# A change to a kernel

A Trainium2 kernel in Tile for eight cores. Each change is traced through the code before it is run; then its result is given, and at the end why.

## The inputs

From the reference program:

~~~python
D_MODEL = 1024
BATCH = 1
SEQ = 512
DEPTH = 2
GRID_W = 64
CTX_LEN = 256
N_MIXERS = 2
N_ATTN_LAYERS = (DEPTH + 1) // 2
N_SSM_LAYERS = DEPTH // 2
EPS = 1e-6
HEAD_DIM = 64
N_HEADS = D_MODEL // HEAD_DIM
N_KV_HEADS = N_HEADS // 4
Q_PER_KV = N_HEADS // N_KV_HEADS
Q_DIM = N_HEADS * HEAD_DIM
QKV_DIM = (N_HEADS + 2 * N_KV_HEADS) * HEAD_DIM
WINDOW = 128
BLOCK = 128
ROPE_FREQS = HEAD_DIM // 4
ROPE_BASE = 10000.0
D_INNER = 2 * D_MODEL
SSM_HEAD_DIM = 64
SSM_HEADS = D_INNER // SSM_HEAD_DIM
SSM_GROUPS = 8
HEADS_PER_GROUP = SSM_HEADS // SSM_GROUPS
D_STATE = 128
D_CONV = 3
CHUNK = 128
CONV_DIM = D_INNER + 2 * SSM_GROUPS * D_STATE
IN_PROJ_DIM = D_INNER + CONV_DIM + 2 * SSM_HEADS
D_FF = ((8 * D_MODEL // 3 + 255) // 256) * 256
kernel_name = "hybrid_swa_ssd_diffusion_trunk"
F32 = jnp.float32
~~~

The reference program's inputs, by name, type and shape, before any split over the cores:

~~~text
x: bfloat16 [1, 512, 1024]
c: bfloat16 [1, 1024]
ctx: bfloat16 [1, 256, 1024]
c_ctx: bfloat16 [1024]
ada_w: bfloat16 [2, 1024, 6144]
ada_b: bfloat16 [2, 6144]
norm_mix_g: bfloat16 [2, 1024]
norm_ffn_g: bfloat16 [2, 1024]
attn_w_qkv: bfloat16 [1, 1024, 1536]
attn_w_o: bfloat16 [1, 1024, 1024]
attn_sinks: bfloat16 [1, 16]
ssm_w_in: bfloat16 [1, 1024, 6208]
ssm_conv_w: bfloat16 [1, 3, 4096]
ssm_conv_b: bfloat16 [1, 4096]
ssm_dt_bias: bfloat16 [1, 2, 32]
ssm_A_log: bfloat16 [1, 2, 32]
ssm_D: bfloat16 [1, 32]
ssm_norm_g: bfloat16 [1, 2048]
ssm_w_out: bfloat16 [1, 2048, 1024]
ffn_w_gate: bfloat16 [2, 1024, 2816]
ffn_w_up: bfloat16 [2, 1024, 2816]
ffn_w_down: bfloat16 [2, 2816, 1024]
final_norm_g: bfloat16 [1024]
~~~

## The kernel

This version passes the check below. Parts that the changes do not touch are left out, as marked.

~~~python
import numpy as np
import ml_dtypes
from contextlib import ExitStack
from concourse import mybir
import concourse.bass as bass
BF = mybir.dt.bfloat16
F32 = mybir.dt.float32
I32 = mybir.dt.int32
AF = mybir.ActivationFunctionType
OP = mybir.AluOpType
AX = mybir.AxisListType
G8 = [list(range(8))]
ALL = ("core_a", "core_b", "hbm")
EPS = 1e-6
def input_shard_spec():
    return {
        "ada_w": (None, None, ALL),
        "ada_b": (None, ALL),
        "attn_w_o": (None, None, ALL),
        "ssm_w_out": (None, ALL, None),
        "ffn_w_gate": (None, None, ALL),
        "ffn_w_up": (None, None, ALL),
        "ffn_w_down": (None, ALL, None),
    }
def _consts():
    i = np.arange(128)
    a, b = i[:, None], i[None, :]
    parts = {}
    parts["ident"] = np.eye(128)
    parts["le"] = (a <= b) * 1.0
    parts["ge"] = (a >= b) * 1.0
    parts["gt"] = (a > b) * 1.0
    parts["lt"] = (a < b) * 1.0
    parts["nlo"] = np.where(b < a, -1e30, 0.0)
    parts["nhi"] = np.where(b > a, -1e30, 0.0)
    P = np.zeros((128, 128))
    for h in range(2):
        for ax in range(2):
            for f in range(16):
# ... lines 40 to 42 left out
                P[i1, i2] = 1.0
    parts["rot"] = P
    parts["ones"] = np.ones((128, 128))
    t = np.arange(512)
    row, col = t // 64, t % 64
# ... lines 48 to 50 left out
    for h in range(2):
        for ax in range(2):
            pos = (row if ax == 0 else col).astype(np.float32)
            ang = (pos[None, :] * inv[:, None]).astype(np.float32)
            for half in range(2):
                o = h * 64 + ax * 32 + half * 16
                cos[o:o + 16] = np.cos(ang)
                sin[o:o + 16] = np.sin(ang)
    parts["cos"] = cos
    parts["sin"] = sin
    parts["sel"] = (b[:, 0:112] - 48 == a % 16) * 1.0
    parts["m16"] = (a % 16 == b % 16) * 1.0
    off, o = {}, 0
    for k, v in parts.items():
        off[k] = (o, v.shape[1])
        o += v.shape[1]
    return np.concatenate(list(parts.values()), axis=1).astype(ml_dtypes.bfloat16), off
def kernel(tc, ins, outs):
    nc = tc.nc
    V, A, PE, PL, SP = nc.vector, nc.scalar, nc.tensor, nc.gpsimd, nc.sync
    arr, off = _consts()
    cdram = nc.inline_tensor(arr, name="kconsts")
    NC_ = arr.shape[1]
    pid = nc.partition_id()
    ds = bass.ds
    with tc.sbuf_pool(name="sb", bufs=1) as sb, tc.sbuf_pool(name="wk", bufs=2) as wk, \
            tc.psum_pool(name="ps", bufs=8) as ps:
        def pb(shape, dt=F32):
            return ps.tile(shape, dt, name="b", tag="b")
        def mm(out, l, r, start=True, stop=True, sk=False):
            return PE.matmul(out, lhsT=l, rhs=r, start=start, stop=stop, skip_group_check=sk)
        def newton_list(y, x, h, tmp, V=V):
            n = y.shape[-1]
            f = [lambda: V.tensor_scalar(y.bitcast(I32), x.bitcast(I32), 1, None, OP.logical_shift_right),
                 lambda: V.tensor_scalar(y.bitcast(I32), y.bitcast(I32), -1, 0x5F3759DF, OP.mult, OP.add)]
            for _ in range(2):
                for j in range(n):
                    f.append(lambda j=j: V.scalar_tensor_tensor(tmp[:, j:j + 1], y[:, j:j + 1], h[:, j:j + 1], y[:, j:j + 1], OP.mult, OP.mult))
                for j in range(n):
                    f.append(lambda j=j: V.scalar_tensor_tensor(y[:, j:j + 1], tmp[:, j:j + 1], 1.5, y[:, j:j + 1], OP.add, OP.mult))
            return f
        def rsqrt_list(y, x, h, tmp, ss, n, V=V):
            return [lambda: V.tensor_scalar(x, ss, 1.0 / n, EPS, OP.mult, OP.add),
                    lambda: V.tensor_scalar(h, ss, -0.5 / n, -0.5 * EPS, OP.mult, OP.add)] + newton_list(y, x, h, tmp, V)
        class after:
            def __init__(self, *insts):
                self.insts = insts
            def __enter__(self):
                self.es = ExitStack()
                for i in self.insts:
                    self.es.enter_context(tc.issue_after(i.ins))
            def __exit__(self, *a):
                return self.es.__exit__(*a)
        evac_i = [0]
        def evac(out, in_):
            evac_i[0] += 1
            if evac_i[0] % 2:
                A.copy(out, in_)
            else:
                V.tensor_copy(out, in_)
        onesf = sb.tile([128, 128], F32, name="onesf")
        V.memset(onesf[:], 1.0)
        ones1 = sb.tile([128, 2], F32, name="ones1")
        V.memset(ones1[:], 0.0)
        A.activation(ones1[:, 1:2], ones1[:, 0:1], AF.Silu)
        xt = wk.tile([96, 1024], BF, name="xt", tag="junk", bufs=3)
        SP.dma_start(out=xt[0:64, :], in_=ins["x"][0, ds(pid * 64, 64), :])
        SP.dma_start(out=xt[64:96, :], in_=ins["ctx"][0, ds(pid * 32, 32), :])
        c16 = sb.tile([16, 128], BF, name="c16")
        A.dma_start(out=c16[0:8, :], in_=ins["c"][0, :].rearrange("(k p) -> k p", p=128))
        A.dma_start(out=c16[8:16, :], in_=ins["c_ctx"][:].rearrange("(k p) -> k p", p=128))
        idt = sb.tile([128, 128], BF, name="idt")
        A.dma_start(out=idt[:], in_=cdram[:, 0:128])
        cst = sb.tile([128, NC_], BF, name="cst")
        def C(k, n=None):
            o, w = off[k]
            return cst[:, o:o + (n or w)]
        ident = idt[:]
        ada = [wk.tile([128, 8, 768], BF, name=f"ada{l}", tag="hh", bufs=3) for l in range(2)]
        for q in range(2):
            SP.dma_start(out=ada[0][:, 4 * q:4 * q + 4, :], in_=ins["ada_w"][0, 512 * q:512 * q + 512, :].rearrange("(k p) n -> p k n", p=128))
        rows = sb.tile([44, 128], BF, name="rows")
        rows2 = sb.tile([18, 128], BF, name="rows2")
        A.dma_start(out=rows[0:12, :], in_=ins["ada_b"][:, :].rearrange("l (k p) -> (l k) p", p=128))
        A.dma_start(out=rows[12:28, :], in_=ins["norm_mix_g"][:, :].rearrange("l (k p) -> (l k) p", p=128))
        A.dma_start(out=rows[28:44, :], in_=ins["norm_ffn_g"][:, :].rearrange("l (k p) -> (l k) p", p=128))
        cw, cb = ins["ssm_conv_w"], ins["ssm_conv_b"]
        small = sb.tile([128, 32], BF, name="small")
        gfb = sb.tile([64, 256], BF, name="gfb")
        wqkv = ins["attn_w_qkv"][0]
        kp = lambda ap: ap.rearrange("(k p) n -> p k n", p=128)
        kvh = pid // 2
        xo = sb.tile([128, 6, 128], BF, name="xo")
        wq = sb.tile([128, 8, 128], BF, name="wq")
        wv = sb.tile([128, 8, 64], BF, name="wv")
        wkd = sb.tile([128, 8, 128], BF, name="wkd")
        wo = sb.tile([128, 8, 128], BF, name="wo")
        junk = wk.tile([128, 1024], BF, name="junk", tag="junk", bufs=3)
        st = sb.tile([128, 8], F32, name="st")
        A.activation(junk[0:96, :], xt[:], AF.Square, accum_out=st[0:96, 0:1])
        for f in rsqrt_list(st[0:96, 2:3], st[0:96, 1:2], st[0:96, 3:4], st[0:96, 4:5], st[0:96, 0:1], 1024):
            f()
        xh = wk.tile([96, 1024], BF, name="xh", tag="junk", bufs=3)
        V.tensor_scalar(xh[:], xt[:], st[0:96, 2:3], None, OP.mult)
        xg_m = sb.tile([128, 8, 96], BF, name="xg_m")
# ... lines 156 to 159 left out
        xg = wk.tile([128, 8, 768], BF, name="xg", tag="hh", bufs=3)
        def gather(out, msg, stream, pat="R p f -> S p R f"):
            with tc.collective(replica_groups=G8, shared_outs=[out], sems=1, stream=stream) as cc:
                (r,) = cc.sems
                inc = cc.remote_dma_broadcast_einops(out, msg, remote_sem=r, repeat=pat)
                cc.wait_inc(r, inc, acquire=[out])
        def alltoall(out, msg, stream, pat="R p S f -> S p R f"):
            with tc.collective(replica_groups=G8, shared_outs=[out], sems=1, stream=stream) as cc:
                (r,) = cc.sems
                inc = cc.remote_dma_broadcast_einops(out, msg, remote_sem=r, rearrange=pat)
                cc.wait_inc(r, inc, acquire=[out])
        pT = pb([128, 16], BF)
        PE.transpose(pT[:], c16[:], ident[0:16, 0:16])
        scT = sb.tile([128, 16], BF, name="scT")
# ... lines 174 to 176 left out
        cols = sb.tile([128, 44], F32, name="cols")
# ... lines 178 to 180 left out
        def mod_mm(l):
            pm = pb([128, 6, 2])
            for j in range(6):
                for k in range(8):
                    mm(pm[:, j, :], ada[l][:, k, 128 * j:128 * j + 128],
                       scT[:].rearrange("p (s k) -> p k s", k=8)[:, k, :], k == 0, k == 7)
            mo = sb.tile([128, 12], F32, name=f"mo{l}")
            V.tensor_tensor(mo[:].rearrange("p (j s) -> p j s", s=2), pm[:],
                            cols[:, 6 * l:6 * l + 6].unsqueeze(2).to_broadcast([128, 6, 2]), OP.add)
            return mo
        def mod_ag(l, mo):
            mf = sb.tile([128, 8, 12], F32, name=f"mf{l}")
            if l == 0:
                with tc.collective(replica_groups=G8, shared_outs=[xg[:], mf[:]], sems=2, stream="a") as cc:
# ... lines 195 to 198 left out
                    cc.wait_inc(r1, i1, acquire=[mf[:]])
            else:
                gather(mf[:], mo[:], "m")
            mfs.append(mf)
            mods.append(mf[:].rearrange("p r (j s) -> p (r j) s", s=2))
        def mod_own(l):
            mf = mfs[l]
            ow = sb.tile([128, 6, 2], F32, name=f"own{l}")
            V.tensor_copy(ow[:], mf[:].rearrange("p r (j s) -> p (r j s)", s=2).rearrange("p (m d s) -> p m d s", m=6, s=2)[:, :, ds(pid, 1), :].rearrange("p m o s -> p (m o) s"))
            own.append(ow)
        mo0 = mod_mm(0)
        mod_ag(0, mo0)
        mod_own(0)
        def gate(t):
            V.tensor_copy(t, mo0[0:1, 0:1])
# ... lines 214 to 216 left out
        for u in range(2):
            SP.dma_start(out=wkd[:, :, 64 * u:64 * u + 64], in_=kp(wqkv[:, ds(kvh * 64 + 1024, 64)]))
        SP.dma_start(out=small[:, 0:2], in_=ins["attn_sinks"][0, ds(pid * 2, 2)].partition_broadcast(128))
        SP.dma_start(out=wq[:], in_=kp(wqkv[:, ds(pid * 128, 128)]))
        SP.dma_start(out=wv[:], in_=kp(wqkv[:, ds(kvh * 64 + 1280, 64)]))
        SP.dma_start(out=cst[:], in_=cdram[:, :])
        SP.dma_start(out=xo[:, 0:2, :], in_=ins["ctx"][0, :, ds(pid * 128, 128)].rearrange("(t p) d -> p t d", p=128))
        SP.dma_start(out=xo[:, 2:6, :], in_=ins["x"][0, :, ds(pid * 128, 128)].rearrange("(t p) d -> p t d", p=128))
        SP.dma_start(out=wo[:], in_=kp(ins["attn_w_o"][0]))
        for tap in range(3):
            r0 = 0
            if True:
                SP.dma_start(out=rows2[r0 + 4 * tap:r0 + 4 * tap + 2, :], in_=cw[0, tap, ds(pid * 256, 256)].rearrange("(k p) -> k p", p=128))
                SP.dma_start(out=rows2[r0 + 4 * tap + 2:r0 + 4 * tap + 4, :],
                             in_=cw[0, tap, 2048:4096].rearrange("(a c) -> a c", a=2)[:, ds(pid * 128, 128)])
        SP.dma_start(out=rows2[12:14, :], in_=cb[0, ds(pid * 256, 256)].rearrange("(k p) -> k p", p=128))
        SP.dma_start(out=rows2[14:16, :], in_=cb[0, 2048:4096].rearrange("(a c) -> a c", a=2)[:, ds(pid * 128, 128)])
        SP.dma_start(out=rows2[16:18, :], in_=ins["ssm_norm_g"][0, ds(pid * 256, 256)].rearrange("(k p) -> k p", p=128))
        for d in range(2):
            SP.dma_start(out=small[:, 4 + 4 * d:8 + 4 * d], in_=ins["ssm_dt_bias"][0, d, ds(pid * 4, 4)].partition_broadcast(128))
            SP.dma_start(out=small[:, 12 + 4 * d:16 + 4 * d], in_=ins["ssm_A_log"][0, d, ds(pid * 4, 4)].partition_broadcast(128))
        SP.dma_start(out=small[:, 20:24], in_=ins["ssm_D"][0, ds(pid * 4, 4)].partition_broadcast(128))
        for q in range(4):
            SP.dma_start(out=gfb[16 * q:16 * q + 16, :], in_=ins["final_norm_g"][256 * q:256 * q + 256].partition_broadcast(16))
        wg, wu, wd = [], [], []
        def alloc_ffn(l):
            wg.append(wk.tile([128, 8, 352], BF, name=f"wg{l}", tag="wg", bufs=1))
            wu.append(wk.tile([128, 8, 352], BF, name=f"wu{l}", tag="wu", bufs=1))
            wd.append(wk.tile([128, 3, 1024], BF, name=f"wd{l}", tag="wd", bufs=1))
        def load_ffn(l, src=None):
            alloc_ffn(l)
            if src is not None:
                V.tensor_copy(wg[l][0:1, 0, 0:1], src)
                V.tensor_copy(wu[l][0:1, 0, 0:1], src)
                V.tensor_copy(wd[l][0:1, 0, 0:1], src)
            SP.dma_start(out=wg[l][:], in_=kp(ins["ffn_w_gate"][l]))
            SP.dma_start(out=wu[l][:], in_=kp(ins["ffn_w_up"][l]))
            SP.dma_start(out=wd[l][:, 0:2, :], in_=ins["ffn_w_down"][l, 0:256, :].rearrange("(k p) n -> p k n", p=128))
            SP.dma_start(out=wd[l][0:96, 2, :], in_=ins["ffn_w_down"][l, 256:352, :])
        load_ffn(0)
        SP.dma_start(out=ada[1][:], in_=ins["ada_w"][1].rearrange("(k p) n -> p k n", p=128))
        win = ins["ssm_w_in"][0]
        wx = sb.tile([128, 8, 4, 128], BF, name="wx")
        wz = sb.tile([128, 8, 264], BF, name="wz")
        wdt = sb.tile([128, 8, 64], BF, name="wdt")
        wout = sb.tile([128, 2, 1024], BF, name="wout")
        sp_order.__exit__(None, None, None)
        def load_ssm(src):
# ... lines 265 to 274 left out
            SP.dma_start(out=wdt[:], in_=kp(win[:, 6144:6208]))
            SP.dma_start(out=wout[:], in_=ins["ssm_w_out"][0].rearrange("(k p) n -> p k n", p=128))
        gown = sb.tile([128, 4], F32, name="gown")
        V.tensor_copy(gown[:], cols[:, 12:44].rearrange("p (m d) -> p m d", d=8)[:, :, ds(pid, 1)].rearrange("p m o -> p (m o)"))
        Aown = sb.tile([128, 3, 2], F32, name="Aown")
        def aown(i, l, m, g):
            V.tensor_scalar(Aown[:, i, :], own[l][:, m, :], 1.0, gown[:, g:g + 1], OP.add, OP.mult)
        aown(0, 0, 4, 2)
        A0 = sb.tile([128, 8, 2], F32, name="A0")
        V.scalar_tensor_tensor(A0[:], mods[0][:, 8:16, :], 1.0, cols[:, 12:20].unsqueeze(2).to_broadcast([128, 8, 2]), OP.add, OP.mult)
        hT0 = wk.tile([128, 8, 768], BF, name="hT0", tag="hh", bufs=3)
        xgv = xg[:].rearrange("p r (k t) -> p r k t", k=8)
        res = sb.tile([128, 768], F32, name="res0")
        nsink = sb.tile([128, 2], F32, name="nsink")
        sinkf = sb.tile([128, 2], F32, name="sinkf")
        hs = [None]
        def hscale(k, c0, n, t0, tn, si):
            o = hT0[:, k, c0:c0 + n].rearrange("p (r t) -> p r t", r=8)
            i = xgv[:, :, k, t0:t0 + tn]
            if k % 8 in (2, 5, 7):
                A.activation(o, i, AF.Identity, bias=mods[0][:, k, si:si + 1], scale=A0[:, k, si:si + 1])
            else:
                hs[0] = V.tensor_scalar(o, i, A0[:, k, si:si + 1], mods[0][:, k, si:si + 1], OP.mult, OP.add)
        for k in range(8):
# ... lines 299 to 301 left out
        ET = mybir.EngineType
        man = tc.manual_schedule(engines={ET.PE, ET.DVE, ET.Activation})
        man.__enter__()
        qT = sb.tile([128, 768], BF, name="qT")
        kT = sb.tile([128, 768], BF, name="kT")
        vt = sb.tile([128, 6, 65], BF, name="vt")
        def vproj(t):
            p = pb([128, 64])
            for k in range(8):
                mm(p[:], hT0[:, k, 128 * t:128 * t + 128], wv[:, k, :], k == 0, k == 7)
            evac(vt[:, t, 0:64], p[:])
# ... lines 313 to 320 left out
        def proj_x(wt):
            p = pb([128, 512])
            for k in range(8):
                mm(p[:], wt[:, k, :], hT0[:, k, 256:768], k == 0, k == 7)
            raw = wk.tile([128, 512], BF, name="raw", tag="k1", bufs=4)
            A.copy(raw[:], p[:])
            return raw
        def rope(raw, dst):
            p2 = pb([128, 512])
            mm(p2[:], C("rot"), raw[:])
            t1 = wk.tile([128, 512], BF, name="ropet", tag="k1", bufs=4)
            V.tensor_tensor(t1[:], p2[:], C("sin"), OP.mult)
            V.tensor_tensor(raw[:], raw[:], C("cos"), OP.mult)
            V.tensor_tensor(dst[:, 256:768], raw[:], t1[:], OP.add)
        streams = [(0, 256), (256, 256), (512, 256)]
        oTs = [sb.tile([128, n], BF, name=f"oT{i}") for i, (_, n) in enumerate(streams)]
# ... lines 337 to 339 left out
        def attn_tiles(tq):
            kts = [(0, None), (1, None)]
            if tq >= 2:
                n = tq - 2
                for b in (n - 1, n, n + 1):
                    if 0 <= b < 4:
                        kts.append((2 + b, {n - 1: "nlo", n + 1: "nhi"}.get(b)))
            return kts
        flip = {"nlo": "nhi", "nhi": "nlo"}
        def score_all(tq, kts, dm=None):
            tr = dm is not None
            Ss = [pb([128, 4, 128]) for _ in range(2)]
            Sx = pb([128, 2, 128]) if len(kts) > 4 else None
            n4 = min(len(kts), 4)
            def score(o, kt, h, stop):
                ql, kl = qT[hps[h], 128 * tq:128 * tq + 128], kT[hps[h], 128 * kt:128 * kt + 128]
                return mm(o, kl if tr else ql, ql if tr else kl, not tr, stop, tr)
            def mask(o, m, stop):
                return mm(o, ident, C(flip[m] if tr else m), False, stop, tr)
            if tr:
                for h in range(2):
                    mm(Ss[h][:, 0:n4, :], C("ones"), dm[:, h:h + 1, :].to_broadcast([128, n4, 128]), True, False, True)
            for j, (kt, m) in enumerate(kts[:4]):
                last = j == n4 - 1 or not tr
                for h in range(2):
                    lp = score(Ss[h][:, j, :], kt, h, m is None and last)
                if m:
                    for h in range(2):
                        lp = mask(Ss[h][:, j, :], m, last)
            for kt, m in kts[4:]:
                ks, qs = kT[:, 128 * kt:128 * kt + 128], qz[:, :, 128 * (tq - 3):128 * (tq - 3) + 128]
                if tr:
                    mm(Sx[:], C("ones"), dm[:], True, False, True)
                    mm(Sx[:], ks, qs, False, False, True)
                    lp = mm(Sx[:], ident, C(flip[m]).unsqueeze(1).to_broadcast([128, 2, 128]), False, True, True)
                else:
                    for h in range(2):
                        mm(Sx[:, h, :], qs[:, h, :], ks, True, False)
                        lp = mm(Sx[:, h, :], ident, C(m), False, True)
            return Ss, Sx, lp
        def attn_A(tq):
# ... lines 381 to 383 left out
            mx = wk.tile([128, 12], F32, name="mx", tag="mx", bufs=4)
# ... lines 385 to 391 left out
            dm = wk.tile([128, 2, 128], BF, name="dm", tag="dm", bufs=2)
            for h in range(2):
                V.tensor_scalar(dm[:, h, :], ident, nm[:, h:h + 1], 8.0, OP.mult, OP.mult)
            nb = wk.tile([128, 2], BF, name="nb", tag="nb", bufs=2)
# ... lines 396 to 398 left out
        def attn_B(a):
            tq, kts, mx, dm, _, _ = a
            n4 = min(len(kts), 4)
            Ts, Tx, _ = score_all(tq, kts, dm)
            pr = wk.tile([128, 2, 5, 128], BF, name="pr", tag="pr", bufs=4)
            for h in range(2):
                A.activation(pr[:, h, 0:n4, :], Ts[h][:, 0:n4, :], AF.Exp, scale=0.125)
            if Tx is not None:
                A.activation(pr[:, :, 4, :], Tx[:], AF.Exp, scale=0.125)
            es = wk.tile([128, 2], F32, name="es", tag="es", bufs=4)
            A.activation(es[:], mx[:, 6:8], AF.Exp)
            return kts, pr, es
        def attn_P(b):
            kts, pr, es = b
            po = pb([128, 2, 65])
            for h in range(2):
                for j, (kt, _) in enumerate(kts):
                    mm(po[:, h, :], pr[:, h, j, :], vt[:, kt, :], j == 0, j == len(kts) - 1)
            rc = wk.tile([128, 2], F32, name="rc", tag="rc")
            V.tensor_tensor(rc[:], po[:, :, 64], es[:], OP.add)
            V.reciprocal(rc[:], rc[:])
            ob = wk.tile([128, 2, 64], BF, name="ob", tag="ob", bufs=3)
            V.tensor_tensor(ob[:], po[:, :, 0:64], rc[:].unsqueeze(2).to_broadcast([128, 2, 64]), OP.mult)
            return ob
        def attn_O(t, ob):
            si = t // 2
            pT = pb([128, 128], BF)
            PE.transpose(pT[:], ob[:].rearrange("p a b -> p (a b)"), ident)
            V.tensor_copy(oTs[si][:, 128 * (t % 2):128 * (t % 2) + 128], pT[:])
            if t % 2:
                r = wk.tile([128, 8, 256], BF, name="rcvo", tag="rcv", bufs=6)
                gather(r[:], oTs[si][:], si)
                rcv_o.append(r)
        uC = sb.tile([128, 3, 258], BF, name="uC")
        x3 = res[:, 256:768]
        DT = sb.tile([128, 6, 8], F32, name="DT")
        ab = sb.tile([128, 2, 6, 4], BF, name="ab")
        KT = [128, 128, 96]
        SRC = [1, 0, 0]
        x1 = x2 = res
        def axpy(dst, p, g, x):
            V.scalar_tensor_tensor(dst, p, g, x, OP.mult, OP.add)
        def send_a(x, n, ai, s):
            msgf = wk.tile([128, 130], F32, name="nmsg", tag="nmsg", bufs=3)
            sq = wk.tile([128, 256], BF, name="sq", tag="sq")
            A.activation(sq[:, 0:n], x, AF.Square)
            V.tensor_scalar(msgf[:].bitcast(BF)[:, 0:n], x, Aown[:, ai, s:s + 1], None, OP.mult)
            return msgf, sq
        def send_b(ms, n, stream):
            msgf, sq = ms
            nt = n // 128
            p = pb([128, 2])
            for j in range(nt):
                mm(p[:, j:j + 1], sq[:, 128 * j:128 * j + 128], C("ones", 1))
            V.tensor_copy(msgf[:, n // 2:n // 2 + nt], p[:, 0:nt])
            r = wk.tile([128, 8, 130], F32, name="rcvn", tag="rcv", bufs=6)
            gather(r[:, :, 0:n // 2 + nt], msgf[:, 0:n // 2 + nt], stream)
            return r
        class Ops:
            def __init__(self):
                self.todo = []
            def step(self, k=99):
                for f in self.todo[:k]:
                    f()
                del self.todo[:k]
        def recv_chain(r, n):
            nt = n // 128
            o = Ops()
            sm = wk.tile([128, 10], F32, name="nsm", tag="nsm", bufs=4)
            dg = wk.tile([128, 256], F32, name="dg", tag="dg", bufs=3)
            ssv = r[:, :, n // 2:n // 2 + nt].rearrange("p r t -> p t r")
            o.todo.append(lambda: V.tensor_reduce(sm[:, 0:nt], ssv, axis=AX.X, op=OP.add))
            o.todo += rsqrt_list(sm[:, 4:4 + nt], sm[:, 2:2 + nt], sm[:, 8:8 + nt], sm[:, 6:6 + nt], sm[:, 0:nt], 1024)
            for j in range(nt):
                o.todo.append(lambda j=j: V.tensor_scalar(dg[:, 128 * j:128 * j + 128], ident, sm[:, 4 + j:5 + j], None, OP.mult))
            o.sm, o.dg = sm, dg
            return o
        def recv_rb(ch, n):
            p = pb([128, n])
            ch.step()
            mm(p[:], onesf[:], ch.dg[:, 0:n])
            rb = wk.tile([128, 256], F32, name="rb", tag="rb", bufs=3)
            A.copy(rb[:, 0:n], p[:])
            return rb
        def ffn_bias(l, shv, ns):
            pbi = pb([128, 2, 3, ns])
            for gi, wt in enumerate((wg[l], wu[l])):
                for ct in range(3):
                    for k in range(8):
                        mm(pbi[0:KT[ct], gi, ct, :], wt[:, k, 128 * ct:128 * ct + KT[ct]], shv[:, k, 0:ns], k == 0, k == 7)
            fb = sb.tile([128, 2, 3, ns], F32, name=f"fb{l}")
            V.tensor_copy(fb[:, :, 0:2, :], pbi[:, :, 0:2, :])
            V.tensor_copy(fb[0:96, :, 2, :], pbi[0:96, :, 2, :])
            return fb
        def up_mm(l, r, ct, n, mid=None):
            p = pb([128, 2, 256])
            w = KT[ct]
            r16 = r[:].bitcast(BF)
            for gi, wt in enumerate((wg[l], wu[l])):
                for k in range(8):
                    mm(p[0:w, gi, 0:n], wt[:, k, 128 * ct:128 * ct + w], r16[:, k, 0:n], k == 0, k == 7)
                if gi == 0 and mid is not None:
                    mid()
            return p
        def up_ev(p, rb, ct, fb, s, n, act, nx):
            w = KT[ct]
            t = wk.tile([128, 2, 256], F32, name="gu", tag="gu", bufs=2)
            V.tensor_tensor(t[0:w, :, 0:n], p[0:w, :, 0:n], rb[0:w, 0:n].unsqueeze(1).to_broadcast([w, 2, n]), OP.mult)
            nx.step(4)
            sg = wk.tile([128, 256], BF, name="sg", tag="sg", bufs=3)
            A.activation(sg[0:w, 0:n], t[0:w, 0, 0:n], AF.Silu, bias=fb[0:w, 0, ct, s:s + 1])
            V.scalar_tensor_tensor(act[0:w, ct, 0:n], t[0:w, 1, 0:n], fb[0:w, 1, ct, s:s + 1], sg[0:w, 0:n], OP.add, OP.mult)
            nx.step(1)
        def ffn_up(l, r, fb, s, n, ch, mid=None):
            act = wk.tile([128, 3, 256], BF, name="act", tag="act", bufs=3)
            ps_ = [up_mm(l, r, 0, n), up_mm(l, r, 1, n)]
            rb = recv_rb(ch, n)
            ps_.append(up_mm(l, r, 2, n))
            nx = mid() if mid is not None else Ops()
            for ct in range(3):
                up_ev(ps_[ct], rb, ct, fb, s, n, act, nx)
            return (act, nx) if mid is not None else act
        def down0(act, n, stream):
            msg = wk.tile([128, 8, 256], BF, name="amsg", tag="amsg", bufs=2)
            for s2 in range(4):
                p = pb([128, 2, 256])
                for u in range(2):
                    for k in range(3):
                        mm(p[:, u, 0:n], wd[0][0:KT[k], k, 256 * s2 + 128 * u:256 * s2 + 128 * u + 128], act[0:KT[k], k, 0:n], k == 0, k == 2)
                evac(msg[:, 2 * s2:2 * s2 + 2, 0:n], p[:, :, 0:n])
            r = wk.tile([128, 8, 256], BF, name="rcva", tag="rcv", bufs=6)
            alltoall(r[:, :, 0:n], msg[:, :, 0:n], stream)
            return r
        def red0(r, si):
            s0, n = streams[si]
            p = pb([128, n])
            for R in range(8):
                mm(p[:], ident, r[:, R, 0:n], R == 0, R == 7)
            axpy(x2[:, s0:s0 + n], p[:], own[0][:, 5, SRC[si]:SRC[si] + 1], x1[:, s0:s0 + n])
            return send_a(x2[:, s0:s0 + n], n, 1, SRC[si])
        def wo_mm(si):
            s0, n = streams[si]
            p = pb([128, n])
            for R in range(8):
                mm(p[:], wo[:, R, :], rcv_o[si][:, R, :], R == 0, R == 7)
            axpy(x1[:, s0:s0 + n], p[:], own[0][:, 2, SRC[si]:SRC[si] + 1], res[:, s0:s0 + n])
            return send_a(x1[:, s0:s0 + n], n, 0, SRC[si])
        def residual(t0, t1):
            pT = pb([128, t1 - t0, 128], BF)
            for t in range(t0, t1):
                PE.transpose(pT[:, t - t0, :], xo[:, t, :], ident)
            A.copy(res[:, 128 * t0:128 * t1], pT[:].rearrange("p a b -> p (a b)"))
# ... lines 551 to 564 left out
        qz = sb.tile([128, 2, 256], BF, name="qz")
# ... lines 566 to 572 left out
        for t in range(2, 9):
# ... lines 574 to 589 left out
            if t == 3:
                Aneg = sb.tile([128, 8], F32, name="Aneg")
                A.activation(Aneg[:], small[:, 12:20], AF.Exp)
            if t == 5:
                sh0 = sb.tile([128, 8, 2], BF, name="sh0")
# ... lines 595 to 604 left out
        acts = [wk.tile([128, 3, 256], BF, name="act", tag="act", bufs=3) for _ in range(3)]
# ... lines 606 to 608 left out
        def mid1():
            rn1[1] = send_b(a1, 256, 1)
# ... lines 611 to 613 left out
        def mid2():
            rn1[2] = send_b(a2, 256, 2)
# ... lines 616 to 626 left out
        cols2 = sb.tile([128, 18], F32, name="cols2")
        V.tensor_copy(cols2[:], pT[:])
        wsum = sb.tile([128, 4], F32, name="wsum")
        V.tensor_tensor(wsum[:], cols2[:, 0:4], cols2[:, 4:8], OP.add)
        V.tensor_tensor(wsum[:], wsum[:], cols2[:, 8:12], OP.add)
        dtb = sb.tile([128, 8], F32, name="dtb")
        V.tensor_copy(dtb[:], small[:, 4:12])
        V.tensor_scalar(Aneg[:], Aneg[:], -1.0, None, OP.mult)
        Df = sb.tile([128, 4], F32, name="Df")
        V.tensor_copy(Df[:], small[:, 20:24])
        Did = sb.tile([128, 4, 128], BF, name="Did")
        for h in range(4):
            PL.tensor_scalar(Did[:, h, :], ident, Df[:, h:h + 1], None, OP.mult)
        dgw = sb.tile([128, 3, 4, 128], BF, name="dgw")
# ... lines 641 to 652 left out
        dgl = wk.tile([128, 8, 128], BF, name="dgl", tag="junk", bufs=3)
# ... lines 654 to 657 left out
        sh3 = sb.tile([128, 8, 1], BF, name="sh3")
        V.tensor_copy(sh3[:], mods[1][:, 24:32, 0:1])
        sh1 = sb.tile([128, 8, 2], BF, name="sh1")
# ... lines 661 to 667 left out
        def mid3():
            rn2[0] = send_b(a0, 256, 0)
# ... lines 670 to 675 left out
        scr1 = wk.tile([128, 8192], BF, name="scr1", tag="hh", bufs=3)
        scr2 = wk.tile([128, 8192], BF, name="scr2", tag="hh", bufs=3)
        BC = scr1[:, 0:1024].rearrange("p (i t) -> p i t", i=2)
# ... lines 679 to 686 left out
        xdt = sb.tile([128, 6, 8], F32, name="xdt")
        chs, rbs = [None] * 3, [None] * 3
        def dt_mm(si):
            r16 = rn2[si][:].bitcast(BF)
            pd = pb([128, 2, 8])
            for t in range(2):
                for k in range(8):
                    mm(pd[:, t, :], r16[:, k, 128 * t:128 * t + 128], wz[:, k, 256:264], k == 0, k == 7)
            return pd
        def dt_ev(si, pd):
            for t in range(2):
                V.scalar_tensor_tensor(xdt[:, 2 * si + t, :], pd[:, t, :], chs[si].sm[:, 4 + t:5 + t], dtbs[:, SRC[si], :], OP.mult, OP.add)
        def u_mm(si, ti):
            r16 = rn2[si][:].bitcast(BF)
            p = pb([128, 256])
            for k in range(8):
                mm(p[:], wx[:, k, ti, :], r16[:, k, 0:256], k == 0, k == 7)
            return p
        def u_ev(si, ti, p):
            dst = uC[:, ti, 1:257] if si == 0 else uT[:, ti, 256 * si - 255:256 * si + 1]
            V.tensor_tensor(dst, p[:], rbs[si][:], OP.mult)
        def conv_tm(u, o, t, s):
            p = pb([128, 384])
            mm(p[:], C("ones"), dcb[:, s].rearrange("p t i -> p (t i)"), True, False, True)
            for ti in range(3):
                for tap in range(3):
                    mm(p[:, 128 * ti:128 * ti + 128], u[:, ti, o + tap:o + tap + 128], dgw[:, tap, ti, :], False, ti == 2 and tap == 2, True)
            return p
        def conv_ev(t, p):
            A.activation(xtm[:, t, :], p[:], AF.Silu)
        def scale_x(eng, out, t, w):
            eng.tensor_tensor(out, xtm[:, t, 0:256].rearrange("p (h q) -> p h q", h=4).unsqueeze(1).to_broadcast([128, 2, 4, 64]),
                              w.unsqueeze(3).to_broadcast([128, 2, 4, 64]), OP.mult)
        def inv_col(si):
            iv = wk.tile([128, 2], BF, name="iv", tag="iv")
            V.tensor_tensor(iv[:], chs[si].sm[:, 2:4], chs[si].sm[:, 4:6], OP.mult)
            return iv
        def inv_row(iv):
            p = pb([1, 256])
            for j in range(2):
                mm(p[:, 128 * j:128 * j + 128], iv[:, j:j + 1], ident)
            ir = wk.tile([1, 256], BF, name="ir", tag="ir")
            A.copy(ir[:], p[:])
            return ir
        def z_mm(si, t, ir):
            p = pb([128, 256])
            for k in range(8):
                mm(p[:], rn2[si][:].bitcast(BF)[:, k, 128 * t:128 * t + 128], wz[:, k, 0:256], k == 0, False)
            mm(p[:], ir[:, 128 * t:128 * t + 128], bz[:], False, True)
            return p
        def z_ev(si, t, p):
            A.activation(szs[2 * si - 2 + t], p[:], AF.Silu, scale=chs[si].sm[:, 4 + t:5 + t])
# ... lines 739 to 742 left out
        bu = sb.tile([128, 4, 2], F32, name="bu")
# ... lines 744 to 752 left out
        bz = sb.tile([1, 256], BF, name="bz")
        A.copy(bz[:], pz[0:1, :])
        g2r = wk.tile([128, 1024], BF, name="g2r", tag="junk", bufs=3)
# ... lines 756 to 763 left out
        dtbs = sb.tile([128, 2, 8], F32, name="dtbs")
# ... lines 765 to 769 left out
        cbt = sb.tile([128, 2, 4], F32, name="cbt")
        V.tensor_tensor(cbt[:], bu[:].rearrange("p t s -> p s t"), wsum[:].unsqueeze(1).to_broadcast([128, 2, 4]), OP.mult)
        V.tensor_tensor(cbt[:], cbt[:], cols2[:, 12:16].unsqueeze(1).to_broadcast([128, 2, 4]), OP.add)
        dcb = sb.tile([128, 2, 3, 128], BF, name="dcb")
# ... lines 774 to 800 left out
        dum = sb.tile([128, 2], F32, name="dum")
# ... lines 802 to 818 left out
        RAs = [wk.tile([128, 2, 4, 128], BF, name="RA", tag="pr", bufs=4) for _ in range(4)]
        def ra_mk(c, d, eng):
            eng.tensor_tensor(RAs[c][:, d], m2[:, d, :].unsqueeze(1).to_broadcast([128, 4, 128]),
                              ab[:, d, 2 + c, :].unsqueeze(2).to_broadcast([128, 4, 128]), OP.mult)
# ... lines 823 to 829 left out
        u_ev(2, 2, pu[2])
        pu.append(u_mm(2, 3))
        ra_mk(2, 0, V)
        u_ev(2, 3, pu[3])
        ra_mk(3, 0, V)
        def decays(t0, nt, chained):
            p = pb([128, 6, nt, 4])
            fv, bv = ab[:, 0, t0:t0 + nt, :], ab[:, 1, t0:t0 + nt, :]
            if chained:
# ... lines 839 to 843 left out
                mm(p[:, 3, 0, :], C("lt"), ab[:, 1, t0, :])
            else:
                for i, (nm, v) in enumerate([("le", fv), ("ge", bv), ("gt", fv), ("lt", bv), ("ones", fv), ("ones", bv)]):
                    mm(p[:, i, :, :], C(nm), v)
            k0, k1 = (2, 4) if chained else (0, 6)
            E = sb.tile([128, 6, nt, 4], F32, name=f"E{nt}")
            A.activation(E[:, k0:k1], p[:, k0:k1], AF.Exp)
            w = sb.tile([128, nt, 2, 4], F32, name=f"wgt{nt}")
# ... lines 852 to 865 left out
        for t in range(2):
            xs = wk.tile([128, 2, 4, 64], BF, name="xs", tag="xs", bufs=3)
# ... lines 868 to 876 left out
        def bc_mm(i):
            p = pb([128, 512])
            for tap in range(3):
                mm(p[:], dgw[:, tap, 2 + i, :], uT[:, 2 + i, tap:tap + 512], tap == 0, tap == 2)
            A.activation(BC[:, i, :], p[:], AF.Silu, bias=cbt[:, 0, 2 + i:3 + i])
        def s_mm(c, eng):
            xs = wk.tile([128, 2, 4, 64], BF, name="xs", tag="xs", bufs=3)
            scale_x(eng, xs[:], 2 + c, w4[:, c])
            p = pb([128, 512])
            mm(p[:], xtm[:, 2 + c, 256:384], xs[:].rearrange("p d h q -> p (d h q)"))
            A.copy(Sst[:, c, :], p[:])
        def xd_mk(c):
            scale_x(PL, xd[:, c], 2 + c, DT[:, 2 + c, :].rearrange("p (d h) -> p d h", d=2))
        def step(eng, d, c):
            nx = c + 1 if d == 0 else c - 1
            tot = E[:, 4 + d, c, :].unsqueeze(2).to_broadcast([128, 4, 64])
            eng.tensor_tensor(hbf[:, d, nx], hbf[:, d, c], tot, OP.mult)
            eng.tensor_tensor(hbf[:, d, nx], hbf[:, d, nx], Sst[:, c, 256 * d:256 * d + 256].rearrange("p (h q) -> p h q", h=4), OP.add)
        s_mm(0, PL)
        s_mm(3, V)
        step(PL, 0, 0)
        bc_mm(0)
        s_mm(2, V)
        step(V, 1, 3)
        bc_mm(1)
        s_mm(1, V)
        step(V, 1, 2)
        step(V, 1, 1)
        xd_mk(0)
        step(PL, 0, 1)
        xd_mk(1)
        step(PL, 0, 2)
        xd_mk(2)
        xd_mk(3)
# ... lines 911 to 913 left out
        dsel = sb.tile([128, 8, 128], BF, name="dsel")
        PL.memset(dsel[:], 0.0)
        PL.tensor_copy(dsel[:, ds(pid, 1), :], ident.unsqueeze(1))
        yss = [sb.tile([128, 10], F32, name=f"yss{i}") for i in range(2)]
        Ms, t1s, ygs, ry = {}, {}, {}, []
        pos = {}
        CB = wk.tile([128, 4, 2, 128], BF, name="CB", tag="CB", bufs=1)
        def cb_mk():
            pc = pb([128, 4, 128])
            for c in range(4):
                mm(pc[:, c, :], BC[:, 0, 128 * c:128 * c + 128], BC[:, 1, 128 * c:128 * c + 128])
            V.tensor_tensor(CB[:, 0], m2, pc[:, 0:1, :].to_broadcast([128, 2, 128]), OP.mult)
            V.tensor_tensor(CB[:, 1], m2, pc[:, 1:2, :].to_broadcast([128, 2, 128]), OP.mult)
            cb = wk.tile([128, 2, 128], BF, name="cb", tag="dm", bufs=2)
            A.copy(cb[:], pc[:, 2:4, :])
            for c in range(2, 4):
                PL.tensor_tensor(CB[:, c], m2, cb[:, c - 2:c - 1, :].to_broadcast([128, 2, 128]), OP.mult)
        def po_mm(c):
            pos[c] = pb([128, 512])
            for d in range(2):
                mm(pos[c][:, 256 * d:256 * d + 256], BC[:, 1, 128 * c:128 * c + 128], hbf[:, d, c].rearrange("p h q -> p (h q)"))
        def m_mk(c):
            M = wk.tile([128, 2, 4, 128], BF, name="M", tag="pr", bufs=4)
            V.tensor_tensor(M[:], Gms[c].unsqueeze(1).to_broadcast([128, 2, 4, 128]),
                            CB[:, c].unsqueeze(2).to_broadcast([128, 2, 4, 128]), OP.mult)
            Ms[c] = M
        def t_mk(c):
            t1 = wk.tile([128, 2, 4, 64], BF, name="t1", tag="k1", bufs=4)
            V.tensor_tensor(t1[:], pos[c][:].rearrange("p (d h q) -> p d h q", d=2, h=4),
                            E[:, 0:2, c, :].unsqueeze(3).to_broadcast([128, 2, 4, 64]), OP.mult)
            t1s[c] = t1
        def py(c):
            t = 2 + c
            p = pb([128, 256])
            for h in range(4):
                mm(p[:, 64 * h:64 * h + 64], Did[:, h, :], xtm[:, t, 64 * h:64 * h + 64], h == 0, False, True)
            for h in range(4):
                for d in range(2):
                    mm(p[:, 64 * h:64 * h + 64], Ms[c][:, d, h, :], xd[:, c, d, h, :], False, False, True)
            for d in range(2):
                mm(p[:], ident, t1s[c][:, d].rearrange("p h q -> p (h q)"), False, d == 1, True)
            yg = wk.tile([128, 256], BF, name="yg", tag="yg")
            V.tensor_tensor(yg[:], p[:], szs[c], OP.mult)
            jk = wk.tile([128, 256], BF, name="jk", tag="jk")
            A.activation(jk[:], yg[:], AF.Square, accum_out=yss[c // 2][:, c % 2:c % 2 + 1])
            ygs[c] = yg
        def tr(c):
            pT = pb([128, 2, 128], BF)
            for u in range(2):
                PE.transpose(pT[:, u, :], ygs[c][:, 128 * u:128 * u + 128], ident)
            for u in range(2):
                A.activation(yT[:, u, 128 * c:128 * c + 128], pT[:, u, :], AF.Copy, scale=cols2[:, 16 + u:17 + u])
        def yr(hf, eng):
            y = yss[hf]
            o = Ops()
            o.todo += rsqrt_list(y[:, 4:6], y[:, 2:4], y[:, 8:10], y[:, 6:8], y[:, 0:2], 256, eng)
            return o
        def wout_mm(hf, mid=None):
            y = yss[hf]
            msg = wk.tile([128, 8, 256], BF, name="amsg", tag="amsg", bufs=2)
            for tt in range(2):
                for q in range(2):
                    p = pb([128, 512])
                    for u in range(2):
                        mm(p[:], yT[:, u, 256 * hf + 128 * tt:256 * hf + 128 * tt + 128], wout[:, u, 512 * q:512 * q + 512], u == 0, u == 1)
                    o = msg[:, 4 * q:4 * q + 4, 128 * tt:128 * tt + 128]
                    pv = p[:].rearrange("p (s d) -> p s d", s=4)
                    if q:
                        A.activation(o, pv, AF.Copy, scale=y[:, 4 + tt:5 + tt])
                    else:
                        V.tensor_scalar(o, pv, y[:, 4 + tt:5 + tt], None, OP.mult)
                    if q + tt == 0 and mid is not None:
                        mid()
            r = wk.tile([128, 8, 256], BF, name="rcva", tag="rcv", bufs=6)
            alltoall(r[:], msg[:], 1 + hf)
            ry.append(r)
        cb_mk()
        po_mm(0)
# ... lines 992 to 1003 left out
        tr(0)
        pz2.append(z_mm(2, 1, ir))
        tr(1)
        yr(0, V).step()
        py(2)
        z_ev(2, 1, pz2[1])
        po_mm(3)
        def red1(hf):
            p = pb([128, 256])
            for tt in range(2):
                for R in range(8):
                    mm(p[:, 128 * tt:128 * tt + 128], ry[hf][:, R, 128 * tt:128 * tt + 128], ident, R == 0, R == 7)
            axpy(x3[:, 256 * hf:256 * hf + 256], p[:], own[1][:, 2, 0:1], x2[:, 256 + 256 * hf:512 + 256 * hf])
            return send_a(x3[:, 256 * hf:256 * hf + 256], 256, 2, 0)
        rn3 = [None, None]
        wout_mm(0)
        m_mk(3)
        t_mk(3)
        tr(2)
        py(3)
        fb1 = ffn_bias(1, sh3, 1)
        m16 = sb.tile([64, 64], F32, name="m16")
        V.tensor_copy(m16[:], C("m16")[0:64, 0:64])
        tr(3)
        yr(1, V).step()
        x3b = sb.tile([128, 512], BF, name="x3b")
        a0 = red1(0)
        def mid0():
            rn3[0] = send_b(a0, 256, 1)
        wout_mm(1, mid0)
        A.copy(x3b[:, 0:256], x3[:, 0:256])
        rf = [wk.tile([128, 2, 1024], BF, name=f"rf{i}", tag="rcv", bufs=6) for i in range(2)]
        fm = [None, None]
        def down1(hf, act, tt):
            if tt == 0:
                fm[hf] = wk.tile([128, 2, 1024], BF, name="fmsg", tag="amsg", bufs=2)
            msg = fm[hf]
            for q in range(2):
                p = pb([128, 512])
                o = p[:]
                mm(o, x3b[:, 256 * hf + 128 * tt:256 * hf + 128 * tt + 128], dsel[:, 4 * q:4 * q + 4, :].rearrange("p a b -> p (a b)"), True, False)
                for k in range(3):
                    mm(o, act[0:KT[k], k, 128 * tt:128 * tt + 128], wd1g[0:KT[k], k, 512 * q:512 * q + 512], False, k == 2)
                evac(msg[:, tt, 512 * q:512 * q + 512], o)
            alltoall(rf[hf][:, tt, :], msg[:, tt, :], 2 * hf + tt, "R (S p) f -> S (R p) f")
        ov = outs[0][0].rearrange("(h t r p) (q d) -> h t q p r d", h=2, t=2, r=8, q=4)
        def final(hf, tt):
            o = C("sel")
            pf = pb([64, 256])
            fs = sb.tile([64, 6], F32, name=f"fs{hf}{tt}")
            jk = wk.tile([128, 256], BF, name="jk", tag="jk")
            pg = wk.tile([128, 256], F32, name="pfg", tag="rb", bufs=3)
            for q in range(4):
                mm(pf[:], o[:, 48 - 16 * q:112 - 16 * q], rf[hf][:, tt, 256 * q:256 * q + 256], q == 0, q == 3)
            A.activation(jk[0:64, :], pf[:], AF.Square, accum_out=fs[:, 0:1])
            V.tensor_tensor(pg[0:64, :], pf[:], gfb[:], OP.mult)
            pss = pb([64, 1])
            mm(pss[:], m16[:], fs[:, 0:1])
            for f in rsqrt_list(fs[:, 2:3], fs[:, 1:2], fs[:, 3:4], fs[:, 4:5], pss[:], 1024):
                f()
            ob = wk.tile([128, 256], BF, name="ob_f", tag="yg")
            V.tensor_scalar(ob[0:64, :], pg[0:64, :], fs[:, 2:3], None, OP.mult)
            og = wk.tile([64, 8, 256], BF, name="og", tag="hh", bufs=3)
            gather(og[:], ob[0:64, :], 2 * hf + tt)
            for q in range(4):
                (A if hf * tt and q >= 2 else SP).dma_start(out=ov[hf, tt, q], in_=og[16 * q:16 * q + 16, :, :])
        ch0 = recv_chain(rn3[0], 256)
        ch0.step()
        act0, act1 = [wk.tile([128, 3, 256], BF, name="act", tag="act", bufs=3) for _ in range(2)]
        p0 = up_mm(1, rn3[0], 0, 256)
        rb0 = recv_rb(ch0, 256)
        a1 = red1(1)
        def mid1():
            rn3[1] = send_b(a1, 256, 2)
        p1 = up_mm(1, rn3[0], 1, 256, mid1)
# ... lines 1079 to 1083 left out
        up_ev(p2, rb0, 2, fb1, 0, 256, act0, ch1)
        ch1.step()
        p0 = up_mm(1, rn3[1], 0, 256)
        p1 = up_mm(1, rn3[1], 1, 256)
        rb1 = recv_rb(ch1, 256)
        up_ev(p0, rb1, 0, fb1, 0, 256, act1, nothing)
        p2 = up_mm(1, rn3[1], 2, 256)
        up_ev(p1, rb1, 1, fb1, 0, 256, act1, nothing)
        down1(0, act0, 0)
        up_ev(p2, rb1, 2, fb1, 0, 256, act1, nothing)
        down1(0, act0, 1)
        down1(1, act1, 0)
        final(0, 0)
        down1(1, act1, 1)
        final(0, 1)
        final(1, 0)
        final(1, 1)
        man.__exit__(None, None, None)
~~~

## The check

Each version is built for the chip and then run in the instruction-level simulator with its race detector on. The run must end, and the outputs must be finite and agree with the reference within bounds. A version can fail by a data race, a semaphore race, a deadlock, NaN or inf, wrong values, a read of memory that it has not written, or a refusal by the build. The simulator fills memory that was never written with NaN and refuses most reads of bytes that still belong to an earlier tile. Tile gives a tile its slot at its first write; tiles of one tag take their slots in the order in which the code first writes them, while other ready work may be reordered; a deadlock over slots is found when the kernel is built.

## Change 1, to the kernel above

~~~diff
--- before.py
+++ after.py
@@ -58,8 +58,9 @@
                 sin[o:o + 16] = np.sin(ang)
     parts["cos"] = cos
     parts["sin"] = sin
-    parts["sel"] = (b[:, 0:112] - 48 == a % 16) * 1.0
-    parts["m16"] = (a % 16 == b % 16) * 1.0
+    parts["sel"] = (b[:, 0:68] - 3 == 4 * (a % 16)) * 1.0
+    parts["m4"] = (a // 4 == b // 4)[:, 0:64] * 1.0
+    parts["r4"] = (a == b % 4)[:, 0:64] * 1.0
     off, o = {}, 0
     for k, v in parts.items():
         off[k] = (o, v.shape[1])
@@ -137,6 +138,7 @@
         cw, cb = ins["ssm_conv_w"], ins["ssm_conv_b"]
         small = sb.tile([128, 32], BF, name="small")
         gfb = sb.tile([64, 256], BF, name="gfb")
+        gfq = sb.tile([4, 256], BF, name="gfq")
         wqkv = ins["attn_w_qkv"][0]
         kp = lambda ap: ap.rearrange("(k p) n -> p k n", p=128)
         kvh = pid // 2
@@ -236,8 +238,7 @@
             SP.dma_start(out=small[:, 4 + 4 * d:8 + 4 * d], in_=ins["ssm_dt_bias"][0, d, ds(pid * 4, 4)].partition_broadcast(128))
             SP.dma_start(out=small[:, 12 + 4 * d:16 + 4 * d], in_=ins["ssm_A_log"][0, d, ds(pid * 4, 4)].partition_broadcast(128))
         SP.dma_start(out=small[:, 20:24], in_=ins["ssm_D"][0, ds(pid * 4, 4)].partition_broadcast(128))
-        for q in range(4):
-            SP.dma_start(out=gfb[16 * q:16 * q + 16, :], in_=ins["final_norm_g"][256 * q:256 * q + 256].partition_broadcast(16))
+        SP.dma_start(out=gfq[:], in_=ins["final_norm_g"][:].rearrange("(q d) -> q d", q=4))
         wg, wu, wd = [], [], []
         def alloc_ffn(l):
             wg.append(wk.tile([128, 8, 352], BF, name=f"wg{l}", tag="wg", bufs=1))
@@ -1023,7 +1024,10 @@
         py(3)
         fb1 = ffn_bias(1, sh3, 1)
         m16 = sb.tile([64, 64], F32, name="m16")
-        V.tensor_copy(m16[:], C("m16")[0:64, 0:64])
+        V.tensor_copy(m16[:], C("m4")[0:64, :])
+        pg4 = pb([64, 256])
+        mm(pg4[:], C("r4")[0:4, :], gfq[:])
+        V.tensor_copy(gfb[:], pg4[:])
         tr(3)
         yr(1, V).step()
         x3b = sb.tile([128, 512], BF, name="x3b")
@@ -1046,27 +1050,32 @@
                     mm(o, act[0:KT[k], k, 128 * tt:128 * tt + 128], wd1g[0:KT[k], k, 512 * q:512 * q + 512], False, k == 2)
                 evac(msg[:, tt, 512 * q:512 * q + 512], o)
             alltoall(rf[hf][:, tt, :], msg[:, tt, :], 2 * hf + tt, "R (S p) f -> S (R p) f")
-        ov = outs[0][0].rearrange("(h t r p) (q d) -> h t q p r d", h=2, t=2, r=8, q=4)
-        def final(hf, tt):
+        ov = outs[0][0].rearrange("(h t r p) (q d) -> h t (p q) r d", h=2, t=2, r=8, q=4)
+        def final_mm(hf, tt):
             o = C("sel")
             pf = pb([64, 256])
             fs = sb.tile([64, 6], F32, name=f"fs{hf}{tt}")
             jk = wk.tile([128, 256], BF, name="jk", tag="jk")
             pg = wk.tile([128, 256], F32, name="pfg", tag="rb", bufs=3)
             for q in range(4):
-                mm(pf[:], o[:, 48 - 16 * q:112 - 16 * q], rf[hf][:, tt, 256 * q:256 * q + 256], q == 0, q == 3)
+                mm(pf[:], o[:, 3 - q:67 - q], rf[hf][:, tt, 256 * q:256 * q + 256], q == 0, q == 3)
             A.activation(jk[0:64, :], pf[:], AF.Square, accum_out=fs[:, 0:1])
-            V.tensor_tensor(pg[0:64, :], pf[:], gfb[:], OP.mult)
             pss = pb([64, 1])
             mm(pss[:], m16[:], fs[:, 0:1])
-            for f in rsqrt_list(fs[:, 2:3], fs[:, 1:2], fs[:, 3:4], fs[:, 4:5], pss[:], 1024):
-                f()
+            ch = Ops()
+            ch.todo.append(lambda: V.tensor_tensor(pg[0:64, :], pf[:], gfb[:], OP.mult))
+            ch.todo += rsqrt_list(fs[:, 2:3], fs[:, 1:2], fs[:, 3:4], fs[:, 4:5], pss[:], 1024)
+            return hf, tt, ch, fs, pg
+        def final_out(st_):
+            hf, tt, ch, fs, pg = st_
+            ch.step()
             ob = wk.tile([128, 256], BF, name="ob_f", tag="yg")
             V.tensor_scalar(ob[0:64, :], pg[0:64, :], fs[:, 2:3], None, OP.mult)
             og = wk.tile([64, 8, 256], BF, name="og", tag="hh", bufs=3)
             gather(og[:], ob[0:64, :], 2 * hf + tt)
-            for q in range(4):
-                (A if hf * tt and q >= 2 else SP).dma_start(out=ov[hf, tt, q], in_=og[16 * q:16 * q + 16, :, :])
+            SP.dma_start(out=ov[hf, tt], in_=og[:])
+        def final(hf, tt):
+            final_out(final_mm(hf, tt))
         ch0 = recv_chain(rn3[0], 256)
         ch0.step()
         act0, act1 = [wk.tile([128, 3, 256], BF, name="act", tag="act", bufs=3) for _ in range(2)]
@@ -1096,6 +1105,14 @@
         final(0, 0)
         down1(1, act1, 1)
         final(0, 1)
-        final(1, 0)
-        final(1, 1)
+        f0 = final_mm(1, 0)
+        f0[2].step(4)
+        f1 = final_mm(1, 1)
+        f0[2].step(1)
+        f1[2].step(1)
+        while f0[2].todo:
+            f0[2].step(1)
+            f1[2].step(2)
+        final_out(f0)
+        final_out(f1)
         man.__exit__(None, None, None)
~~~

### Trace

1. The diff, hunk by hunk.
 - `_consts`: `sel` goes from 112 to 68 columns, `m16` (128) becomes `m4` (64) and `r4` (64).
 - New SBUF tile `gfq` [4, 256] BF.
 - Four broadcast loads of `gfb` become one load of `gfq`.
 - The `m16` tile is filled from `m4`; a PSUM tile `pg4` (tag "b") and one matmul fill `gfb`.
 - `ov` gets merged `(p q)`; `final` splits into `final_mm` and `final_out`; output goes out in one SP DMA.
 - The tail interleaves the two last chains, `f0` and `f1`.

2. Constants. `a` is [128, 1] and `b` [1, 128], so the `sel` comparison is [128, 68], `m4` is [128, 128] cut to 64 columns, and `r4` likewise. All have 128 rows, so `np.concatenate` along axis 1 holds. The width sum falls by 240 - 196 = 44 columns. `off` is computed from `v.shape[1]`, and `ident` stays first, so `cdram[:, 0:128]` still fetches it. A printed reader of the old name would raise a KeyError: the only printed `C("m16")` is the one replaced. Parts of the kernel are left out; no printed line reads that key.

3. Does `o[:, 3 - q:67 - q]` select correctly and stay inside? For q = 0 the slice is 3:67, for q = 3 it is 0:64; both are 64 wide and inside 68. Column m of the slice is column m + 3 - q of `sel`, which is 1 where m - q = 4·(a % 16), so m = 4p + q. For q = 1, row 18 (p = 2) hits m = 9. The rows with the same p are the eight R shares, since the alltoall pattern is "R (S p) f -> S (R p) f". Thus `pf[4p+q]` is the sum over R of columns 256q..256q+255. Every other m receives zero from that q, and the accumulation runs from q == 0 with start to q == 3 with stop over the same 64 × 256 output, one bank (1 KiB). An odd bf16 offset is 2-byte aligned, which the Trainium skill's SBUF page allows (a start at a multiple of the element size).

4. Sum of squares. `fs[:, 0:1]` is the row sum for (p, q). `m4` is 1 where a//4 == b//4, so `mm(pss[:], m16[:], fs[:, 0:1])` adds the four q of one p, giving 1024 values; `rsqrt_list(..., 1024)` divides by that. `C("m4")[0:64, :]` is [64, 64], the shape of `m16`. Consistent with the new row order.

5. Who writes `gfb` now? `SP.dma_start(out=gfq[:], ...)` gives row q the values 256q..256q+255. `C("r4")[0:4, :]` as lhsT is [4, 64] with r4[k, m] = (k == m % 4); `gfq` is [4, 256]. The output is [64, 256] with row m = `gfq[m % 4]`, matching q = m % 4. Both operands are bf16 in SBUF starting at partition 0, output is fp32 in PSUM. `V.tensor_copy(gfb[:], pg4[:])` reads PSUM and writes bf16 SBUF; one nonzero term per sum, so the values are exact. All 64 rows are written before the first `final`, and the dependency is tracked by tile. If a left-out line touches `gfb` early, the full copy still overwrites it later.

6. Could `pg4` jam the eight PSUM slots, PE, DVE and ACT being in written order? It sits after `ffn_bias(1, sh3, 1)`, whose `pbi` is copied out at its end. `pos[3]` has been read by `t_mk(3)`, and the `py(3)` result by its multiply. `pg4` is read by the very next DVE instruction, and its matmul depends only on `cst` and `gfq`, both early SP loads. No later instruction is needed to free a slot for it.

7. Space: `gfq` adds 512 B per partition and `cst` loses 88 B, so growth is about 424 B. The total cannot be formed from the printed lines, and the growth is small.

8. Output pattern. `outs[0][0]` is 512 × 1024; steps are p: 1024, q: 256 (count 4), d: 1. p and q are adjacent and 4 · 256 = 1024, so `(p q)` merges to step 256, count 64. r steps 16·1024. `ov[hf, tt]` is [64, 8, 256], the shape of `og`; partition 4p + q, share r, element d lands at token (h, t, r, p), column 256q + d. `ident`-style gather "R p f -> S p R f" puts core r's d block in slot r. Rows agree with step 3. The SBUF side takes its partitions from dim 0 only.

9. Closures. `pg`, `pf`, `fs`, `pss` are locals of each `final_mm` call, so `f0` and `f1` lambdas hold their own tiles; `j=j` is bound in `newton_list`. With n = 1 the chain has 1 + 2 + 2 + 4 = 9 entries. `f0`: step(4) then step(1) leaves 4. `f1`: step(1) leaves 8. The loop runs four trips, f0 by one and f1 by two: trip 1 leaves 3 and 6, trip 3 leaves 1 and 2, trip 4 leaves 0 and 0. `final_out` calls `step()` on an empty list, then scales by `fs[:, 2:3]`, which the chain has finished. For `final(0, 0)`, `ch.step()` runs all nine at once.

10. Is `pg` written before use, and can its slot deadlock? Its write is entry 0, the read is in `final_out`. Tag "rb" has 3 slots: in order rb0, rb1, pg00, pg01, pg10, pg11. At f1's write, pg10 is still live, but pg00 and pg01 have been read by earlier DVE instructions, and rb1 ended with the last `up_ev`. "jk" (2 slots) is freed by ACT itself. "yg" obs are freed by their gathers, issued in the old order. PSUM holds pf and pss twice, four of eight.

11. Does `pf` of (1,1), now ahead of the gather of (1,0), close a cycle? Its matmuls wait for the alltoall of stream 3, sent by `down1(1, act1, 1)`, which on every core precedes `final(0, 1)` and needs nothing from the gather of stream 2. So f0's remaining steps are delayed behind f1's data but never depend on themselves. The ACT squares wait only on those matmuls.

12. PSUM conflicts: `pf` is read by the ACT square and later by the DVE multiply. The skill's PSUM page says reads against reads on one bank also collide; Tile serializes same-bank pairs of two engines within a tensor, so the multiply follows the square. Moving the multiply after the `pss` matmul in the code only moves it behind a different tile.

13. Removed ACT output DMAs: the single SP DMA reads `og` after the gather's `acquire=[out]`, and the release of its "hh" slot waits for it. The order of the four `og` tiles is unchanged.

14. Weighing: no access without a writer and no cycle was found. The riskiest new piece is the 4p + q row order, which must agree in `sel`, `m4`, `r4` and `ov`; `"(h t r p) (q d) -> h t (p q) r d"` closes it. The forecast is a pass.

Verdict before the run: it passes the check (chance of passing: 92 in 100).

### Result

The version passed the check.

## Why change 1 passed

A near version read memory that it had not written, or went out of bounds:

~~~text
concourse.bass_interp.WorkerFailure: Worker process crashed during simulation: 1 (exit code 1), 2 (exit code 1), 3 (exit code 1), 4 (exit code 1), 5 (exit code 1), 7 (exit code 1), 8 (exit code 1)
Worker 1 raised ValueError: og_2642: access pattern [[32768, 4], [256, 128], [1, 256]] at element offset 0, with 2-byte elements, spans bytes [0, 65536) of each partition, counted from the tensor's first byte there, but the tensor's bytes there are [0, 4096). On trn2 a run past the end does not wrap into the next partition: it lands on whatever is allocated after the tensor in the same one. Keep the access inside the tensor, or allocate one tensor that covers the whole range
[cut]
~~~

From that version to this one (the hunks that bear on the fault; 2 others are left out):

~~~diff
--- before.py
+++ after.py
@@ -59,6 +59,7 @@
     parts["cos"] = cos
     parts["sin"] = sin
-    parts["sel"] = (b[:, 0:112] - 48 == a % 16) * 1.0
-    parts["m16"] = (a % 16 == b % 16) * 1.0
+    parts["sel"] = (b[:, 0:68] - 3 == 4 * (a % 16)) * 1.0
+    parts["m4"] = (a // 4 == b // 4)[:, 0:64] * 1.0
+    parts["r4"] = (a == b % 4)[:, 0:64] * 1.0
     off, o = {}, 0
     for k, v in parts.items():
@@ -1024,5 +1025,8 @@
         fb1 = ffn_bias(1, sh3, 1)
         m16 = sb.tile([64, 64], F32, name="m16")
-        V.tensor_copy(m16[:], C("m16")[0:64, 0:64])
+        V.tensor_copy(m16[:], C("m4")[0:64, :])
+        pg4 = pb([64, 256])
+        mm(pg4[:], C("r4")[0:4, :], gfq[:])
+        V.tensor_copy(gfb[:], pg4[:])
         tr(3)
         yr(1, V).step()
@@ -1046,6 +1050,6 @@
                     mm(o, act[0:KT[k], k, 128 * tt:128 * tt + 128], wd1g[0:KT[k], k, 512 * q:512 * q + 512], False, k == 2)
                 evac(msg[:, tt, 512 * q:512 * q + 512], o)
-            alltoall(rf[hf][:, tt, :], msg[:, tt, :], 2 * hf + tt, "R (p S) f -> S (R p) f")
-        ov = outs[0][0].rearrange("(h t p r) (q d) -> h t q p r d", h=2, t=2, r=8, q=4)
+            alltoall(rf[hf][:, tt, :], msg[:, tt, :], 2 * hf + tt, "R (S p) f -> S (R p) f")
+        ov = outs[0][0].rearrange("(h t r p) (q d) -> h t (p q) r d", h=2, t=2, r=8, q=4)
         def final_mm(hf, tt):
             o = C("sel")
@@ -1055,5 +1059,5 @@
             pg = wk.tile([128, 256], F32, name="pfg", tag="rb", bufs=3)
             for q in range(4):
-                mm(pf[:], o[:, 48 - 16 * q:112 - 16 * q], rf[hf][:, tt, 256 * q:256 * q + 256], q == 0, q == 3)
+                mm(pf[:], o[:, 3 - q:67 - q], rf[hf][:, tt, 256 * q:256 * q + 256], q == 0, q == 3)
             A.activation(jk[0:64, :], pf[:], AF.Square, accum_out=fs[:, 0:1])
             pss = pb([64, 1])
@@ -1070,5 +1074,5 @@
             og = wk.tile([64, 8, 256], BF, name="og", tag="hh", bufs=3)
             gather(og[:], ob[0:64, :], 2 * hf + tt)
-            SP.dma_start(out=ov[hf, tt], in_=og[:].rearrange("(q p) r d -> q p r d", q=4))
+            SP.dma_start(out=ov[hf, tt], in_=og[:])
         def final(hf, tt):
             final_out(final_mm(hf, tt))
~~~

The near version failed at its output store. There `SP.dma_start(out=ov[hf, tt], in_=og[:].rearrange("(q p) r d -> q p r d", q=4))` splits the partition axis of `og`, so `p` becomes a later dimension whose step is one whole row: 8 x 256 = 2048 elements. Since 16 such rows follow on from the 8 steps of 256, p and r fold into `[256, 128]`, and the message shows `[[32768, 4], [256, 128], [1, 256]]`. Dim 0 steps 32768, which is 16 rows. The rule, from the skill pages on DMA and SBUF, is that only dim 0 selects partitions; the message adds that a run past the end does not wrap into the next partition. The later dimensions therefore cover 128 x 256 x 2 = 65536 bytes of one partition, where `og` has 4096.

This version passes `in_=og[:]`, whose dim 0 is the 64 partitions. The q split moves to DRAM, where `ov` ends in `(p q) r d`: q steps 256 and p steps 1024 = 4 x 256, so the pair is one run. That needs row 4p + q, supplied by `4 * (a % 16)` with `o[:, 3 - q:67 - q]`; `m4` sums the four rows of one token, and `r4` spreads the gains as `m % 4`.

On a chip. No chip run of this version is shown, and a pass in the simulator leaves that open.

The trace in hindsight. The forecast was right. Step 8 decided it: `og` and `ov[hf, tt]` are both [64, 8, 256], p and q merge because 4 x 256 = 1024, and the SBUF side keeps its partitions in dim 0, the point on which the near version failed. Step 3 secured the matching rows. Recounted: 240 - 196 = 44 columns, 512 - 88 = 424 B, nine chain entries, four left for `f0` and eight for `f1` before four loop trips. Step 2 (an unseen reader of `m16`) and step 5 (an early touch of `gfb`) left doubts over omitted lines, and step 7 formed no space total; the passing build and run settle these for the simulator.

To carry over. When four DMAs over partition blocks become one, check that the SBUF operand still has all its partitions in dim 0, and that the reordering is done on the DRAM side. Then check that the selection, sum and gain matrices use the same new row order.
